# A change to a kernel

A Trainium2 kernel in raw Bass. Each change is traced through the code before it is run; then its result is given, and at the end why.

## The inputs

From the reference program:

~~~python
D_MODEL = 1024
BATCH = 1
SEQ = 512
DEPTH = 2
PLE_DIM = 256
HEAD_DIM = 64
SB_WIDTH = D_MODEL // 4
SB_HEADS = SB_WIDTH // HEAD_DIM
MLA_WIDTH = D_MODEL // 2
MLA_HEADS = MLA_WIDTH // HEAD_DIM
MLA_NOPE_DIM = 64
MLA_ROPE_DIM = 32
MLA_V_DIM = HEAD_DIM
MLA_Q_RANK = 384
MLA_KV_RANK = 256
CONV_WIDTH = D_MODEL // 4
CONV_K = 3
MIX_WIDTH = SB_WIDTH + MLA_WIDTH + CONV_WIDTH
IN_SIZES = (SB_WIDTH, SB_WIDTH, SB_WIDTH,
            MLA_Q_RANK, MLA_KV_RANK, MLA_ROPE_DIM,
            CONV_WIDTH, CONV_WIDTH, CONV_WIDTH)
IN_WIDTH = sum(IN_SIZES)
D_FF = 2816
Q_BLOCK = 128
ROPE_BASE = 10000.0
EPS = 1e-6
NEG_INF = -1e30
N_HEADS_A = 12
N_KV_A = 4
IDX_HEADS = 8
IDX_DIM = 64
IDX_ROPE_DIM = 32
TOPK_MAX = 256
DIL_PATTERNS = ((128, 1), (512, 4), (2048, 16))
HEADS_PER_DIL = 4
N_MEM_HEADS = 4
MEM_TOKENS = 256
D_FF_2 = ((8 * D_MODEL // 3 + 255) // 256) * 256
BLK = 128
ROPE_THETA = 10000.0
NEG = -1e30
A_IN = sum(A_SIZES)
B_IN = sum(B_SIZES)
def setup_inputs(seed=0):
    out = dict(first_inputs(seed))
    for name, value in second_inputs(seed + 1).items():
        if name != "x":
            out[name + "_2"] = value
    return out
def setup_inputs(seed=0):
    import zlib
    import numpy as np
    out = dict(_drawn_inputs(seed))
    spreads = {}
    factors = {'g_mla_q': 6.565,
     'g_mla_kv': 4.512,
     'g_ple_pre': 3.488,
     'l0_norm_mix_2': 7.922,
     'l0_norm_mem_2': 8.0,
     'l0_norm_ffn_2': 7.766,
     'l1_norm_mix_2': 8.0,
     'l1_norm_mem_2': 22.373,
     'l1_norm_ffn_2': 21.551}
    for name, (base, spread) in spreads.items():
        noise = np.random.default_rng([zlib.crc32(name.encode()), seed]).standard_normal(out[name].shape)
        drawn = base * np.exp(spread * noise) if base else spread * noise
        out[name] = __import__('jax').numpy.asarray(drawn.astype(out[name].dtype))
    for name, factor in factors.items():
        out[name] = (out[name] * factor).astype(out[name].dtype)
    return out
~~~

## The kernel

This version passes the check below. Parts that the changes do not touch are left out, as marked.

~~~python
from contextlib import ExitStack, contextmanager
from dataclasses import dataclass
import numpy as np
import concourse.bass as bass
from concourse import mybir
P = 128
D, S, DEPTH = 1024, 512, 2
KD = D // P
QB = S // P
PLE = 256
HD = 64
FF = 2816
KF = FF // P
# ... lines 14 to 26 left out
TILES = 8
# ... lines 28 to 31 left out
HALF = S // 2
HALF_K = KD // 2
EARLY_M = 4
EARLY_PIECES = 12
UP_PIECES, DOWN_PIECES = 2 * PLAIN, EARLY_PIECES + 3 * (KD - EARLY_M)
FFN_PIECES = UP_PIECES + DOWN_PIECES
FFNS = 2 * DEPTH + 2
RING = 4
# ... lines 40 to 46 left out
W_FFN0, W_MIX1, W_FFN1, W_FINAL, W_MEM0, W_MEM1, W_FIRST = range(0, 56, 8)
W_INV = 56
NW = W_INV + 3
C_ID, C_TRI, C_ONEN, C_PMLA, C_PFULL, C_PIDX = range(0, 6 * P, P)
# ... lines 51 to 57 left out
LOG_EXP = "natural_log_exp_and_others"
# ... lines 59 to 76 left out
    def full(self, s, k=1):
        self.items[s.name] = self.items.get(s.name, 0) + k
        return self._value(s) + self.credit.get(s.name, 0)
# ... lines 80 to 98 left out
def program(nc, A, trips):
# ... lines 100 to 106 left out
    def sb(name, shape, dt=F32, offset=None):
        n = int(np.prod(shape[1:])) * (2 if dt == BF16 else 4)
        o = region(-(-n // 32) * 32) if offset is None else offset
        return nc.alloc_sbuf_tensor_at(name, list(shape), dt, offset=o)
    KB, LINE = 1024, 128
    X = sb("X", [P, KD, S])
    HHo, HLo = region(16 * KB), region(16 * KB)
    HH = sb("HH", [P, KD, S], F32R, offset=HHo)
    HL = sb("HL", [P, KD, S], F32R, offset=HLo)
    slot_at = [region(8 * KB) for _ in range(RING)]
    RS = sb("RS", [P, S])
    RYo = region(2 * KB)
    RY = sb("RY", [P, S], offset=RYo)
    YSS = sb("YSS", [P, S])
# ... lines 121 to 128 left out
    Y = sb("Y", [P, KD, S], offset=Yo)
# ... lines 130 to 133 left out
    VALL = sb("VALL", [P, DEPTH * NV + NW])
# ... lines 135 to 146 left out
    raw = [sb(f"raw{j}", [P, TILES * P], offset=o) for j, o in enumerate(slot_at)]
    WL = [sb(f"WL{j}", [P, TILES * P], F32R, offset=o) for j, o in enumerate(slot_at)]
    WH = [sb(f"WH{j}", [P, TILES * P], F32R, offset=o + 4 * KB) for j, o in enumerate(slot_at)]
    HID = sb("HID", [P, KF, S], offset=ar)
    HIDL = sb("HIDL", [P, KF, S], F32R, offset=ar)
# ... lines 152 to 170 left out
    VT = sb("VT", [P, 3, QB, 4 * HD], offset=ar + 76 * KB)
# ... lines 172 to 177 left out
    XM = sb("XM", [P, 2, QB, 2 * 4 * QB], offset=ar + 44 * KB + 1856)
# ... lines 179 to 181 left out
    OL = {"dil": sb("OLb", [P, KD // 2, S], F32R, offset=ar + 64 * KB), "mla": HL}
    OL["dsa"] = sb("OLa", [P, KD, S], F32R, offset=ar + 24 * KB)
    OH["mem_dil"], OL["mem_dil"] = OH["dil"], OL["dil"]
    PH = sb("PH", [P, 2, S], F32R, offset=HHo + 12 * KB)
    PL = sb("PL", [P, 2, S], F32R, offset=HLo + 12 * KB)
    PRAW = sb("PRAW", [P, 2, S], offset=HLo + 8 * KB)
# ... lines 188 to 193 stand in the diff
    SBE = [sb("SBE0", [P, 2, S], offset=SQo), sb("SBE1", [P, 2, S], offset=ar + 52 * KB)]
    SBL = sb("SBL", [P, 2, 10 * P], offset=Yo)
    SBW = sb("SBW", [P, 2, 10 * P], offset=HHo + 4 * KB)
    POSI = sb("POSI", [P, S], I32, offset=HLo)
    POSF = sb("POSF", [P, S], offset=HLo + 2 * KB)
    ARG = sb("ARG", [P, 2, S], offset=HLo + 4 * KB)
    newF = sb("newF", [P, 2, S], offset=HHo)
# ... lines 201 to 207 stand in the diff
        return ctx.enter_context(nc.semaphore(name))
    landed = [sem(f"w_landed{j}") for j in range(RING + 4)]
    a_in, c_in, b_in, a2_in, d_in, ac_in = map(sem, ("a_in", "c_in", "b_in", "a2_in", "d_in", "ac_in"))
    sum_ready, part_hi, part_lo, part_used = map(sem, ("sum_ready", "part_hi", "part_lo", "part_used"))
    seeded, left_read, quad_scaled, quad_silu, quad_done = map(sem, ("seeded", "left_read", "quad_scaled", "quad_silu", "quad_done"))
# ... lines 213 to 219 stand in the diff
    vec_in, cf_in, consts_in = sem("vec_in"), sem("cf_in"), sem("consts_in")
    consts_ok = sem("consts_ok")
    dve_step = sem("dve_step")
    act_step = sem("act_step")
    x_ready, x_held = sem("x_ready"), sem("x_held")
    hh_ready, hl_ready = sem("hh_ready"), sem("hl_ready")
    sq_ready, sq_used = sem("sq_ready"), sem("sq_used", 2)
    xs_ready, xsum_ready = sem("xs_ready"), sem("xsum_ready")
    xms_ready = sem("xms_ready")
    rs_ready, ry_ready = sem("rs_ready"), sem("ry_ready")
    ysq_ready, yss_step, out_free = sem("ysq_ready"), sem("yss_step"), sem("out_free", 2)
    ms_ready = sem("ms_ready")
    half_out, half_sq, half_ms, half_ry = map(sem, ("half_out", "half_sq", "half_ms", "half_ry"))
# ... lines 233 to 239 stand in the diff
    sbo_ready = sem("sbo_ready")
    cv_ready = sem("cv_ready")
# ... lines 242 to 247 left out
    s_ready, nm_ready, p_exp, p_norm, pt_ready, pv_done = map(sem, ("s_ready", "nm_ready", "p_exp", "p_norm", "pt_ready", "pv_done"))
    pt_done = sem("pt_done", 2)
    part_done = sem("part_done")
    lg_ready, lr_ready, lr_used = sem("lg_ready"), sem("lr_ready"), sem("lr_used", 4)
# ... lines 252 to 258 stand in the diff
    pos_in, tab_saved = sem("pos_in"), sem("tab_saved")
    tab_arg, tab_ok = sem("tab_arg"), sem("tab_ok")
    out_done = sem("out_done")
    saved = {k: nc.dram_tensor(f"table_{k}", (P, 2, S), F32, kind="Internal").ap() for k in "FI"}
    ident, tri, onen = cf[:, C_ID:C_ID + P], cf[:, C_TRI:C_TRI + P], cf[:, C_ONEN:C_ONEN + P]
    W_AT = DEPTH * NV
    w_col = lambda c: VALL[:, W_AT + c:W_AT + c + 1]
# ... lines 266 to 336 left out
    def heads_out(t, bank, which, group):
        end, size, c, b = out_groups(which)[group]
        if b is None:
            return t[which][:, c], bank
        return t[which][:, c:c + 3, b * P:(b + 1) * P], bank[:, 0:3 * P].rearrange("p (c n) -> p c n", c=3)
    def ended_group(which, pairs_done):
        ends = [g[0] for g in out_groups(which)]
# ... lines 344 to 350 stand in the diff
        return (PA, PB)[(pair + (which == "mla")) % 2]
    def score_bank(which, i):
# ... lines 353 to 386 left out
        if which in ("mem_dsa", "mem_dil"):
# ... lines 388 to 393 left out
    PART_SLOTS = (8, 0, 1, 9, 2, 10, 3)
# ... lines 395 to 426 left out
    def _(sp):
        n = Counts(sp, credit, trips)
        turn = 0
        def load(j, lag, into=landed):
            v = n.room(piece_used)
            sp.wait_ge(piece_used, v + (AHEAD - lag))
            sp.dma_start(raw[j][:], A["w"][bass.ds(v - 1, 1)].rearrange("a p n -> p (a n)")).then_inc(into[j], 16)
        def ring(pieces, lag=RING):
            nonlocal turn
            for _ in range(pieces):
                load(turn % RING, lag)
                turn += 1
        def rounds(pieces):
            with n.loop(pieces // RING):
                ring(RING)
        def border():
            ring(RING)
            load(RING, RING + 1)
            load(RING + 1, RING + 2)
# ... lines 446 to 456 stand in the diff
                load(SPARE, 3)
                used = (2, 3, 5)
            else:
                ring(RING + 2)
# ... lines 461 to 463 left out
            plain = n.now(piece_used) - UP_PIECES
            a, c, b, a2 = (raw[slots[i]][:] for i in (0, 1, 3, 4))
            v = n.room(pair_index)
            sp.wait_ge(piece_used, plain + used[0])
            part(a, v, 0, a_in)
            sp.wait_ge(piece_used, plain + used[1])
            part(c, v, 1, c_in)
            sp.wait_ge(piece_used, plain + used[2])
# ... lines 472 to 474 left out
            with n.loop(PAIRS - 1):
                v = n.room(pair_index)
                sp.wait_ge(part_used, n.full(part_used))
                part(a, v, 0, a_in)
                sp.wait_ge(part_lo, n.full(part_lo, 4))
                n.full(part_lo, PRODUCTS - 4)
                part(DX, v, 2, d_in)
                sp.wait_ge(part_used, n.full(part_used))
                part(c, v, 1, c_in)
                sp.wait_ge(part_used, n.full(part_used, 2))
                part(b, v, 3, b_in)
                sp.wait_ge(part_used, n.full(part_used))
# ... lines 487 to 489 left out
            turn = 0
            for j, products in enumerate((2, 1, 2, 2)):
                sp.wait_ge(part_used, n.full(part_used, products))
                sp.nop(nofuse=True)
                load(j, RING, down_in)
# ... lines 495 to 502 stand in the diff
            rounds(KD)
            ffn()
# ... lines 505 to 508 left out
        ffn(False)
        rounds(IN_DIL + 4 + KD // 2)
        ffn(False)
        for k in range(KD):
            sp.wait_ge(yb_ready, DEPTH * KD + k + 1)
            sp.dma_start(A["out"][k], Y[:, k]).then_inc(out_done, 16)
        sp.wait_ge(out_done, 16 * KD)
    @block.gpsimd
    def _(pool):
        n = Counts(pool, credit, trips)
        pool.memset(zero[:], 0.0).then_inc(w_hi, 1)
        pool.wait_ge(w_hi, n.full(w_hi))
        turn = 0
        def split(j, tiles):
            w = tiles * P
            pool.wait_ge(landed[j], n.full(landed[j], 16))
            pool.tensor_tensor(WH[j][:, 0:w], raw[j][:, 0:w], zero[:, 0:1].broadcast_to([P, w]), ALU.subtract).then_inc(w_hi, 1)
            pool.wait_ge(w_hi, n.full(w_hi))
            pool.tensor_tensor(WL[j][:, 0:w], raw[j][:, 0:w], WH[j][:, 0:w], ALU.subtract).then_inc(w_split, 1)
        def ring(pieces, tiles=TILES):
            nonlocal turn
            for _ in range(pieces):
                split(turn % RING, tiles)
                turn += 1
# ... lines 533 to 535 left out
        def border():
            ring(RING)
            pool.wait_ge(hl_ready, n.full(hl_ready, 6))
# ... lines 539 to 541 left out
        def add_to(slot, v, j, s):
            pool.dma_start(raw[slot][:], A["ws"][bass.ds((v - 1) * 4 + j, 1)].rearrange("a p n -> p (a n)"), accum_op=ALU.add).then_inc(s, 16)
        def sums(slots, first):
# ... lines 545 to 547 left out
            pool.tensor_tensor(raw[slots[1]][:], raw[slots[1]][:], DX, ALU.add).then_inc(sum_ready, 1)
            pool.wait_ge(sum_ready, n.full(sum_ready))
            if not first:
                pool.wait_ge(part_used, n.full(part_used, 3))
            pool.wait_ge(a_in, n.full(a_in, 16))
            pool.tensor_tensor(raw[slots[2]][:], raw[slots[1]][:], raw[slots[0]][:], ALU.add).then_inc(sum_ready, 1)
            pool.wait_ge(sum_ready, n.full(sum_ready))
            if not first:
                pool.wait_ge(part_used, n.full(part_used, 3))
                n.full(part_used)
            pool.wait_ge(b_in, n.full(b_in, 16))
            pool.tensor_tensor(raw[slots[5]][:], raw[slots[2]][:], raw[slots[3]][:], ALU.add).then_inc(sum_ready, 1)
            n.full(sum_ready)
# ... lines 561 to 571 stand in the diff
                split(SPARE + 1, TILES)
                split(RING - 1, TILES)
                split(SPARE, TILES)
                pool.wait_ge(piece_used, n.full(piece_used, 4))
                n.full(piece_used, FFN_PIECES - 4)
            else:
                n.full(hl_ready, KD)
                ring(RING + 2)
                split(SPARE, TILES)
                split(SPARE + 1, TILES)
                pool.wait_ge(piece_used, n.full(piece_used, 6))
                n.full(piece_used, FFN_PIECES - 6)
            sums(slots, True)
            with n.loop(PAIRS - 1):
# ... lines 586 to 593 stand in the diff
            rounds(KD)
            n.full(piece_used, IN_A + MH + KD)
            ffn()
            n.full(piece_used, 2 + KD)
            ring(RING)
            split(RING, TILES)
            split(RING + 1, TILES)
            n.full(hl_ready, KD)
            ring(RING)
        border()
        rounds(12)
        pool.wait_ge(ch_ready, n.now(ch_ready) + DEPTH * (KQ + KKV) + KD)
        for half in (slice(0, 4), slice(4, 8)):
            pool.tensor_tensor(NL[:, half], NRAW[:, half], NH[:, half], ALU.subtract).then_inc(cl_ready, 4)
# ... lines 608 to 620 left out
    def _(pe):
        n = Counts(pe, credit, trips)
        pe.sem_inc(piece_used, AHEAD)
        taken = 0
        def next_slot():
            nonlocal taken
            taken += 1
            return (taken - 1) % RING
        def piece(slot, out, hi, lo, tiles, start=True, stop=True, cols=(0, P), first_tile=0, done=piece_used):
            for t in range(tiles):
# ... lines 631 to 633 left out
                mm = pe.matmul(out, WH[slot][:, w], lo[:, t], start=False, stop=stop and t == tiles - 1)
            if done is not None:
                mm.then_inc(done, 1)
        def chunk_high(slot, out, k, skip=False):
            w = slice(k * P, (k + 1) * P)
            pe.matmul(out, WH[slot][:, w], HH[:, k], start=k == 0, stop=False, skip_group_check=skip)
            pe.matmul(out, WL[slot][:, w], HH[:, k], start=False, stop=False, skip_group_check=skip)
        def chunk_low(slot, out, k, skip=False):
            mm = pe.matmul(out, WH[slot][:, k * P:(k + 1) * P], HL[:, k], start=False, stop=k == KD - 1, skip_group_check=skip)
            if k == KD - 1:
                mm.then_inc(piece_used, 1)
# ... lines 645 to 648 left out
        def first_four(outs, fill=0):
# ... lines 650 to 672 left out
        def first_four_by_halves(outs):
# ... lines 674 to 706 left out
            for k in range(2, KD):
                pe.wait_ge(hh_ready, n.full(hh_ready))
# ... lines 709 to 712 left out
                pe.wait_ge(hl_ready, n.full(hl_ready))
# ... lines 714 to 717 left out
        def first_two_by_chunk(outs):
            two = [(next_slot(), out) for out in outs]
            pe.wait_ge(w_split, n.full(w_split, 2))
            for k in range(KD):
                pe.wait_ge(hh_ready, n.full(hh_ready))
                for slot, out in two:
                    chunk_high(slot, out, k)
                pe.wait_ge(hl_ready, n.full(hl_ready))
                for slot, out in two:
                    chunk_low(slot, out, k)
        def whole(out, slot=None):
            slot = next_slot() if slot is None else slot
            pe.wait_ge(w_split, n.full(w_split))
            piece(slot, out, HH, HL, KD)
        def whole_around_mean_square(out, slot):
            pe.wait_ge(w_split, n.full(w_split))
# ... lines 734 to 753 stand in the diff
                pe.wait_ge(part_lo, n.full(part_lo, 2 if i == 3 else 1))
            slot = slots[i]
            for half in range(2):
                o = out[:, tokens_of(half)]
                for k in range(HALF_K):
                    w = slice((half * HALF_K + k) * P, (half * HALF_K + k + 1) * P)
                    pe.matmul(o, WH[slot][:, w], hi[:, k], start=start and half == 0 and k == 0, stop=False, skip_group_check=True)
                    pe.matmul(o, WL[slot][:, w], hi[:, k], start=False, stop=False, skip_group_check=True)
                    mm = pe.matmul(o, WH[slot][:, w], lo[:, k], start=False, stop=half == 1 and k == HALF_K - 1, skip_group_check=True)
            mm.then_inc(part_used, 1)
        def pair(p, slots, first=False):
            def sums_split():
                if first:
# ... lines 767 to 784 left out
        def ffn(normed=True, first=False, after_heads=False, by_halves=False):
            nonlocal taken
            slots = PART_SLOTS
            assert taken % RING == 0
            if normed:
                outs = (gate_bank(0), up_bank(0), gate_bank(1), up_bank(1))
                if first:
                    first_by_piece(outs)
                elif after_heads:
                    first_four_by_halves(outs)
                else:
                    first_four(outs, BORDER_FILL)
# ... lines 797 to 801 left out
                if first:
                    keep_clock(MS_Y, S)
                elif after_heads:
# ... lines 805 to 811 stand in the diff
                    whole(up_bank(m))
                pe.wait_ge(gu_free, n.room(gu_free))
# ... lines 814 to 817 left out
            pair(0, slots, first=True)
            pe.wait_ge(gu_free, n.room(gu_free))
            pair(1, slots)
            with n.loop((PAIRS - 3) // 2):
                for p in range(2):
                    pe.wait_ge(quad_done, n.full(quad_done, 4))
                    pair(p, slots)
# ... lines 825 to 829 left out
            for ks in EARLY_K:
                pe.wait_ge(down_lo, n.full(down_lo))
                slot = next_slot()
                for j, k in enumerate(ks):
                    pe.wait_ge(hid_ready, hid + k + 1)
                    for m in range(EARLY_M):
# ... lines 836 to 838 left out
                        mm = pe.matmul(down_bank(m), WH[slot][:, w], HIDL[:, k], start=False, stop=k == KF - 1)
                mm.then_inc(piece_used, 1)
            pe.wait_ge(quad_done, n.full(quad_done, 4))
            for m in range(KD):
# ... lines 843 to 847 left out
                for q, tiles in enumerate(DOWN):
                    pe.wait_ge(down_lo, n.full(down_lo))
                    if by_halves and m == KD - 1:
                        slot, hi, lo = next_slot(), HIDH[:, 8 * q:], HIDL[:, 8 * q:]
                        mm = half_piece(slot, 0, hi, lo, range(tiles), q == 0, q == 2)
                        if q == 2:
                            mm.then_inc(half_out, 1)
                        mm = half_piece(slot, 1, hi, lo, range(tiles), q == 0, q == 2, q == 2)
# ... lines 856 to 860 left out
        def half_piece(slot, half, hi, lo, order, start=True, stop=True, mean_square=False, late={}):
            out, tokens = LAST[half], tokens_of(half)
            for i, t in enumerate(order):
# ... lines 864 to 870 left out
                mm = pe.matmul(out, WH[slot][:, w], lo[:, t, tokens], start=False, stop=stop and i == len(order) - 1)
# ... lines 872 to 972 left out
        def stick_breaking_and_latent_heads():
# ... lines 974 to 986 left out
            def r(i):
                c, b, x = SB_UNITS[i]
                pe.wait_ge(zsp_ready, n.full(zsp_ready))
                for k in range(b, QB):
                    o = sb_bank(i)[:, (k - b) * P:]
                    at = slice(sb_at(k), sb_at(k) + sb_w(k))
                    mm = pe.matmul(o, tri if k == b else onen, SBL[:, x, at], start=False, stop=k == QB - 1, skip_group_check=True)
                mm.then_inc(e_ready, 1)
            def pv(c):
                pe.wait_ge(w_ready, w_base + 2 * QB * (c + 1))
                pe.wait_ge(vt_done, n.now(vt_done))
                for b in range(QB):
                    for x in range(2):
                        h = 2 * c + x
                        mm = pe.matmul(PD[64 * x:64 * x + 64, c, b * P:S], VT[:, 0, b, h * HD:(h + 1) * HD],
# ... lines 1002 to 1052 left out
        def turn(which):
# ... lines 1054 to 1056 left out
        def rotate(ropes, first=0):
# ... lines 1058 to 1060 left out
        def dil_scores():
# ... lines 1062 to 1065 left out
            for j, (c, b) in enumerate(DIL_PAIRS):
# ... lines 1067 to 1077 left out
                for x in range(2):
                    pe.matmul(dil_bank(j, x)[:, dil_first(b):2 * P], identb[:], mb[:, M_BAND + dil_first(b):M_CAUSAL + P],
                              start=False, stop=True, skip_group_check=True)
                    mm = pe.matmul(dil_bank(j, x)[:, 2 * P:S], identb[:], mb[:, M_CAUSAL:M_DIL16 + P],
# ... lines 1082 to 1085 left out
        def dil_exchange():
            pe.wait_ge(xm_ready, n.full(xm_ready))
            for layout, at in ((0, E_TO_STEP), (1, E_TO_BLOCK)):
                mm = pe.matmul(MS_X[:, layout * P:(layout + 1) * P], exch[:, at:at + P], XM[:, layout].rearrange("p r n -> p (r n)"),
                               start=layout == 0, stop=layout == 1, skip_group_check=True)
            mm.then_inc(x_got, 1)
        def dil_weigh():
            base, out_base = n.now(pt_done), n.now(ol_ready)
            turns, weighed = 0, 0
            for j in range(len(DIL_PAIRS) + 2):
# ... lines 1096 to 1104 left out
                if j >= 2:
# ... lines 1106 to 1111 left out
                    for i in sorted(range(len(blocks)), key=lambda i: (blocks[i][1], blocks[i][0])):
# ... lines 1113 to 1115 left out
                        mm = pe.matmul(PD[64 * x:64 * x + 64, c, cols], v, PRT["dil"][:, at:at + P], start=b == 0 and k == 1,
# ... lines 1117 to 1120 left out
        def attend(which, last_sums=None):
# ... lines 1122 to 1127 left out
            def scores(j):
# ... lines 1129 to 1139 left out
                for s in range(last + 1):
                    for x, (h, q, segs, values, cols) in enumerate(pairs[j]):
                        qa, key, mask, at_mask, at_key, w = (q, *segs[s]) if q is not None else segs[s]
                        mm = pe.matmul(score_bank(which, 2 * j + x)[:, at_key:at_key + w], qa, key, start=s == 0,
                                       stop=s == last and mask is None, skip_group_check=True)
                for x, (h, q, segs, values, cols) in enumerate(pairs[j]):
                    for seg in segs:
                        mask, at_mask = seg[-4], seg[-3]
                        if mask is not None:
                            mm = pe.matmul(score_bank(which, 2 * j + x)[:, at_mask:at_mask + mask.shape[-1]], identb[:], mask,
# ... lines 1150 to 1163 left out
            def weigh(j):
# ... lines 1165 to 1174 left out
                for b in range(blocks):
                    for x, (h, q, segs, values, cols) in enumerate(pairs[j]):
                        o = PD[64 * x:64 * x + 64, group % 2, cols]
                        mm = pe.matmul(o, values[b], turned(which, j, x * blocks + b), start=b == 0, stop=b == blocks - 1,
# ... lines 1179 to 1197 left out
        def heads_piece(which, slot, out, first_tile=0, done=piece_used):
            order, late = OUT_ORDER[which]
            for i, t in enumerate(order):
# ... lines 1201 to 1205 left out
                mm = pe.matmul(out, WH[slot][:, w], OL[which][:, t], start=False, stop=t == order[-1])
            mm.then_inc(done, 1)
        def out_projection(which, normed=True):
# ... lines 1209 to 1239 left out
        def project_dsa():
# ... lines 1241 to 1288 left out
                if p - INDEX < 8:
                    rotate_chunk(p - INDEX)
# ... lines 1291 to 1297 stand in the diff
            ropes = rope_list("dil")
            for p in range(4, IN_DIL):
# ... lines 1300 to 1305 left out
        def memory_heads():
            pe.wait_ge(ch_ready, n.full(ch_ready, KD))
            pe.wait_ge(cl_ready, n.full(cl_ready, KD))
            for c in range(4):
                pe.wait_ge(pj_done, n.room(pj_done))
                pe.wait_ge(w_split, n.full(w_split))
                piece(next_slot(), PA[:, c % 2, 0:MEM], NH, NL, KD)
        for layer in range(DEPTH):
# ... lines 1314 to 1326 left out
        for kind in ("dsa", "dil"):
# ... lines 1328 to 1341 left out
            else:
                pe.wait_ge(pt_done, n.now(pt_done))
                for m in range(KD):
                    output_room(False)
                    if m % 2 == 0:
                        pe.wait_ge(w_split, n.full(w_split))
# ... lines 1348 to 1354 stand in the diff
        def load(dst, src, s):
            act.dma_start(dst, src).then_inc(s, 16)
# ... lines 1357 to 1363 stand in the diff
        def tables_for(what):
            act.nop(nofuse=True)
            if what == LOG_EXP:
                act.preload_act_table_set(what)
            else:
                act.preload_act_table(what)
        def rstd(src, out, size, ready, extra=0.0, w=S):
            act.activation(out[:, 0:w], src[:, 0:w], ACT.Ln, scale=-1.0 / size, bias=epsc[:, 0:1]).then_inc(act_step, 1)
            act.wait_ge(act_step, n.full(act_step))
            act.activation(out[:, 0:w], out[:, 0:w], ACT.Exp, scale=-0.5, bias=0.0 if not extra else lnsc[:, 0:1]).then_inc(ready, 1)
        def embed(m):
            done = piece_used if m % 4 == 3 else part_done
            act.wait_ge(done, n.full(done))
            act.activation(PROJ[:, m], em_bank(m), ACT.Copy).then_inc(em_done, 1)
        def full(k, gain):
            act.activation(BF[:, k], X[:, k], ACT.Copy, scale=gain(k)).then_inc(bf_ready, 1)
        def pre_norm(gain, embedding=False, plain=False, before_ffn=False, down_high=None):
            for k in range(KD):
                if down_high is not None and k in DOWN_AHEAD:
                    down_high(DOWN_AHEAD[k])
                act.wait_ge(x_ready, n.full(x_ready))
                if gain is not None:
# ... lines 1386 to 1398 stand in the diff
            for k in range(KD):
                if k % 2 == 0:
                    act.wait_ge(x_in[k // 2], 16)
                if k >= 4:
                    act.wait_ge(hl_ready, k - 3)
                act.activation(x_bank(k), X[:, k], ACT.Copy).then_inc(x_held, 1)
                act.activation(HH[:, k], X[:, k], ACT.Copy, scale=gain(k)).then_inc(hh_ready, 1)
            for k in range(KD):
                act.activation(Y[:, k], X[:, k], ACT.Square).then_inc(xs_ready, 1)
            for k in range(KD):
                full(k, gain)
            act.wait_ge(xms_ready, n.full(xms_ready))
            rstd(MS_X, RS, D, rs_ready)
        def residual_by_halves(gain, pieces, before_ffn=False):
            first, second = tokens_of(0), tokens_of(1)
            def high_half(k, tokens, s):
                act.activation(HH[:, k, tokens], X[:, k, tokens], ACT.Copy, scale=gain(k)).then_inc(s, 1)
            def square(k):
                act.activation(Y[:, k], X[:, k], ACT.Square).then_inc(xs_ready, 1)
# ... lines 1418 to 1421 left out
            act.activation(SQ[:, 1, second], LAST[1], ACT.Square).then_inc(ysq_ready, 1)
# ... lines 1423 to 1444 left out
        def residual(gain, embedding=False, before_ffn=False):
# ... lines 1446 to 1458 left out
        def ffn(normed=True, layer=None):
            tables_for(ACT.Silu)
            slots = PART_SLOTS
# ... lines 1462 to 1671 left out
        def attend(which):
# ... lines 1673 to 1685 left out
            def copy_turned(j):
                nonlocal turns
                slots = turned_slots(which)
                if j >= slots:
                    act.wait_ge(pv_done, used_base + j - slots + 1)
                if which == "mla" and j == 1:
                    act.wait_ge(ol_ready, low_base + 4)
                for g, m in groups(pair_blocks(pairs[j])):
                    at = j % slots * 2 * S + g * P
                    act.wait_ge(pt_ready, n.full(pt_ready))
                    act.activation(PRT[which][:, at:at + m * P], PC[:, turns % 2, 0:m * P], ACT.Copy).then_inc(pt_done, 1)
                    turns += 1
            for j in range(len(pairs) + late + weighed_late):
# ... lines 1699 to 1707 left out
                group = ended_group(which, finished)
                if group is not None:
                    act.wait_ge(pv_done, used_base + finished)
# ... lines 1711 to 1716 stand in the diff
        for at_layer[0] in range(DEPTH):
            ffn()
            residual_by_halves(lambda k: v_col(V_PRE_MIX + k), 3)
            n.full(piece_used, IN_A)
            act.wait_ge(pj_done, n.full(pj_done, 6))
            squares([PROJ[:, C_CQ + c] for c in range(KQ)], MS_Y, QR, RY, extra=1.0)
            squares([PROJ[:, C_CQ + KQ + c] for c in range(KKV)], MS_X, KVR, YSS)
            for c in range(KQ + KKV):
                act.activation(CH[:, c], PROJ[:, C_CQ + c], ACT.Copy, scale=v_col(V_MQ + c)).then_inc(ch_ready, 1)
# ... lines 1726 to 1736 left out
            for m in range(KD + 1):
# ... lines 1738 to 1741 left out
                if m > 0:
                    act.wait_ge(yb_ready, n.full(yb_ready))
# ... lines 1744 to 1750 left out
        for kind in ("dsa", "dil"):
# ... lines 1752 to 1759 left out
            def memory_high(k):
                gain = w_col((W_MEM0 if kind == "dsa" else W_MEM1) + k)
# ... lines 1762 to 1793 left out
    def _(dve):
# ... lines 1795 to 1827 left out
        def residual_by_halves(post, gain, scratch):
# ... lines 1829 to 1860 left out
            for k in range(2, KD):
# ... lines 1862 to 1869 left out
                dve.tensor_tensor(X[:, k], X[:, k], scratch, ALU.add).then_inc(x_ready, 1)
# ... lines 1871 to 1873 left out
            low_part(KD - 1, gain)
            add_pair_of_squares(6, 2)
            dve.wait_ge(dve_step, n.now(dve_step))
            dve.tensor_tensor(Y[:, 0], Y[:, 0], Y[:, 1], ALU.add).then_inc(xsum_ready, 1)
        def add_pair_of_squares(at, more):
            dve.wait_ge(xs_ready, n.full(xs_ready, more))
            dve.wait_ge(dve_step, n.now(dve_step))
            dve.tensor_tensor(Y[:, 0:2], Y[:, 0:2], Y[:, at:at + 2], ALU.add).then_inc(dve_step, 1)
            n.full(dve_step)
        def sum_squares():
            dve.wait_ge(xs_ready, n.full(xs_ready, KD))
            step(dve.tensor_tensor(Y[:, 0:4], Y[:, 0:4], Y[:, 4:8], ALU.add))
            step(dve.tensor_tensor(Y[:, 0:2], Y[:, 0:2], Y[:, 2:4], ALU.add))
# ... lines 1887 to 1899 stand in the diff
                    ins.then_inc(xsum_ready, 1)
            def low_and_square(k):
                if gain is not None:
                    low_part(k, gain)
                sum_square(k)
            for m in range(KD):
                if down_low is not None and m in DOWN_AHEAD:
                    down_low(DOWN_AHEAD[m])
                if early_bank is not None and m < EARLY_M:
# ... lines 1909 to 1915 left out
                dve.tensor_tensor(X[:, m], X[:, m], bank, ALU.add).then_inc(x_ready, 1)
# ... lines 1917 to 1920 left out
        def add_squares(m):
            dve.wait_ge(ysq_ready, n.full(ysq_ready, 2 if m == 1 else 1))
            dve.tensor_tensor(YSS[:], SQ[:, 0] if m == 1 else YSS[:], SQ[:, m % 2], ALU.add).then_inc(yss_step, 1)
            dve.wait_ge(yss_step, n.full(yss_step))
        def ffn(normed=True, embedding=False):
            dve.wait_ge(rs_ready, n.full(rs_ready))
            slots = PART_SLOTS
# ... lines 1928 to 1958 left out
            def scale(bank, half, sign):
                by = RS[:, tokens_of(half)].unsqueeze(1).broadcast_to([P, 2, HALF])
# ... lines 1961 to 2129 left out
        def low_of(src, c, which="mla"):
# ... lines 2131 to 2151 left out
        def turn(ropes, bank=None, first=0):
# ... lines 2153 to 2164 left out
        def attend(which, steps=None):
# ... lines 2166 to 2318 left out
        def selection_steps(count):
            nonlocal selected
            for _ in range(min(count, len(SELECTION) - selected)):
                selection_step(*SELECTION[selected])
                selected += 1
        def angle(inv, tab, t):
            x, y = ARG[:, 0], ARG[:, 1]
            quarter, shift = ((0.25, np.pi / 2), (0.0, 0.0))[t]
            step(dve.tensor_scalar(x, POSF[:], w_col(W_INV + inv), None, ALU.mult))
            step(dve.tensor_scalar(y, x, 1.0 / TWO_PI, quarter, ALU.mult, ALU.add))
            step(dve.tensor_scalar(y, y, ROUND, None, ALU.add))
            step(dve.tensor_scalar(y, y, ROUND, None, ALU.subtract))
            for part in (PI_A, PI_B, PI_C):
                step(dve.scalar_tensor_tensor(out=x, in0=y, scalar=-part, in1=x, op0=ALU.mult, op1=ALU.add))
# ... lines 2333 to 2339 stand in the diff
            dve.wait_ge(hh_ready, n.full(hh_ready))
            dve.scalar_tensor_tensor(out=HL[:, k], in0=x_bank(k), scalar=w_col(W_FIRST + k), in1=HH[:, k],
                                     op0=ALU.mult, op1=ALU.subtract).then_inc(hl_ready, 1)
            n.full(hl_ready)
# ... lines 2344 to 2351 left out
        for layer in range(DEPTH):
# ... lines 2353 to 2389 left out
        for kind in ("dsa", "dil"):
# ... lines 2391 to 2430 left out
            else:
# ... lines 2432 to 2441 left out
                for p in range(8, IN_DIL):
                    take(kind, p)
                    g, c = p // 6, p % 6
                    if g < 3 and c >= 4:
                        turn(ropes[4 * g + 2 * (c - 4):4 * g + 2 * (c - 4) + 2])
# ... lines 2447 to 2453 left out
                dil_rest()
            plain_residual((1, 1) if kind == "dsa" else (0, 1), lambda k: w_col((W_FFN0 if kind == "dsa" else W_FFN1) + k))
# ... lines 2456 to 2464 stand in the diff
    cf[k, C_ID + k] = 1
    cf[:, C_TRI:C_TRI + P] = -(k[:, None] >= k[None, :]).astype(np.float32)
    cf[:, C_ONEN:C_ONEN + P] = -1
    inv = np.zeros((P, 3), np.float32)
    for col, (c, starts, half) in enumerate(((C_PMLA, (0, 32, 64, 96), ROPE // 2), (C_PFULL, (0, 64), HD // 2), (C_PIDX, (0, 64), 16))):
# ... lines 2470 to 2489 left out
def weight_stream(a):
# ... lines 2491 to 2500 left out
    def ffn(gate, up, down):
        nonlocal ffns
        for m in range(PLAIN):
            put(tiles(gate, m))
            put(tiles(up, m))
        for p in range(PAIRS):
            m = PLAIN + p
            for j, (block, k) in enumerate(((m, 0), (m + PAIRS, 0), (m + PAIRS, HALF_K), (m, HALF_K))):
                for half, w in enumerate((gate, up)):
                    pairs[ffns, p, j, :, half * HALF_K:(half + 1) * HALF_K] = tiles(w, block)[:, k:k + HALF_K]
        ffns += 1
        early = [tiles(down, m) for m in range(EARLY_M)]
        for ks in [(0,)] + [(k, k + 1) for k in range(1, KF - 1, 2)] + [(KF - 1,)]:
            put(*[t[:, k:k + 1] for k in ks for t in early])
        for m in range(EARLY_M, KD):
            t = tiles(down, m)
            for q in range(3):
                put(t[:, 8 * q:8 * q + DOWN[q]])
# ... lines 2519 to 2596 left out
def build(nc, arrays, trips):
    A = {k: nc.dram_tensor(f"in_{k}", v.shape, mybir.dt.from_np(v.dtype), kind="ExternalInput").ap() for k, v in arrays.items()}
    A["out"] = nc.dram_tensor("out_0", (KD, P, S), F32, kind="ExternalOutput").ap()
# ... lines 2600 to 2605 left out
    for _ in range(2):
# ... lines 2607 to 2611 left out
~~~

## The check

Each version is built for the chip and then run in the instruction-level simulator with its race detector on. The run must end, and the outputs must be finite and agree with the reference within bounds. A version can fail by a data race, a semaphore race, a deadlock, NaN or inf, wrong values, a read of memory that it has not written, or a refusal by the build. The simulator fills memory that was never written with NaN and refuses most reads of bytes that still belong to an earlier tile.

## Change 1, to the kernel above

~~~diff
--- before.py
+++ after.py
@@ -188,6 +188,7 @@
     NRAW = sb("NRAW", [P, KD, MEM], offset=Yo)
     PR = sb("PR", [P, 8 * S], offset=Yo)
     PR2 = sb("PR2", [P, 8 * S], offset=HLo)
+    SCALED = sb("SCALED", [P, KD, S], offset=HLo)
     PRM = sb("PRM", [P, 8 * MEM], offset=SQo)
     PRT = {"mla": sb("PRTa", [P, 4 * S], offset=SQo)}
     PRT["dsa"] = PRT["dil"] = PRT["mem_dil"] = sb("PRTb", [P, 8 * S], offset=HHo)
@@ -201,7 +202,7 @@
     newI = sb("newI", [P, 2, S], offset=HHo + 4 * KB)
     PA, PB, PC, PD = (ctx.enter_context(nc.psum_tensor(f"ps{x}", [P, 2, S], F32)) for x in "ABCD")
     MS_Y, MS_X = PD[:, 0], PD[:, 1]
-    x_square = lambda k: Y[:, 0] if k == 0 else (PA[:, 1], MS_Y)[k % 2]
+    x_square = lambda k: Y[:, 0] if k == 0 else YSS[:] if k == KD - 1 else (PA[:, 1], MS_Y)[k % 2]
     credit = {}
     def sem(name, start=0):
         credit[name] = start
@@ -213,7 +214,7 @@
     down_in = [sem(f"down_in{j}") for j in range(RING)]
     down_hi, down_lo = sem("down_hi"), sem("down_lo")
     bf_ready, tf_ready, th_ready, tl_ready = map(sem, ("bf_ready", "tf_ready", "th_ready", "tl_ready"))
-    w_hi = sem("w_hi")
+    w_hi, warm, first_hi, first_lo = map(sem, ("w_hi", "warm", "first_hi", "first_lo"))
     w_split = sem("w_split")
     piece_used = sem("piece_used", AHEAD)
     x_in = [sem(f"x_in{k}") for k in range(4)]
@@ -233,7 +234,7 @@
     half_x, half_hh, half_hl = map(sem, ("half_x", "half_hh", "half_hl"))
     gs_ready, sg_ready, hidh_ready, hid_ready = map(sem, ("gs_ready", "sg_ready", "hidh_ready", "hid_ready"))
     gu_free = sem("gu_free")
-    yb_ready = sem("yb_ready")
+    yb_ready, final_scaled = sem("yb_ready"), sem("final_scaled")
     pj_done = sem("pj_done", 2)
     vt_ready, vt_done = sem("vt_ready"), sem("vt_done", 2)
     z_ready, zl_ready, zsp_ready, e_ready, w_ready = map(sem, ("z_ready", "zl_ready", "zsp_ready", "e_ready", "w_ready"))
@@ -252,7 +253,7 @@
     sel_ready, mask_ready = sem("sel_ready"), sem("mask_ready")
     xm_ready, x_got, x_taken, xd_ready, xe_ready = map(sem, ("xm_ready", "x_got", "x_taken", "xd_ready", "xe_ready"))
     dil_norm = sem("dil_norm")
-    qs_taken = sem("qs_taken")
+    qs_taken, last_square = sem("qs_taken"), sem("last_square")
     p_in, p_ready = sem("p_in"), sem("p_ready")
     em_done = sem("em_done")
     mem_in, late_in = sem("mem_in"), sem("late_in")
@@ -344,7 +345,8 @@
         return ends.index(pairs_done) if pairs_done in ends else None
     def ahead_of(which):
         return 2, 3, 1 if which == "mla" else 2
-    BORDER_FILL = 3 * S
+    BORDER_FILL, WARM = 3 * S, 4
+    OUT_STEPS = ((0, 2), (2, 2), (4, 2), (6, 1), (7, 1))
     START_FILL = {"dsa": 2 * S}
     EXCHANGE_FILL = 2 * S
     def score_banks(which, pair):
@@ -446,11 +448,17 @@
             ring(RING, RING + 2)
         def part(to, v, j, s):
             sp.dma_start(to, A["ws"][bass.ds((v - 1) * 4 + j, 1)].rearrange("a p n -> p (a n)")).then_inc(s, 16)
-        def ffn(normed=True):
+        def ffn(normed=True, first=False):
             nonlocal turn
             slots = PART_SLOTS
             if normed:
-                ring(RING)
+                if first:
+                    ring(1)
+                    for k in (2, 6):
+                        sp.dma_start(X[:, k:k + 2], A["x"][:, k:k + 2]).then_inc(x_in[k // 2], 16)
+                    ring(RING - 1)
+                else:
+                    ring(RING)
                 load(SPARE, RING + 1)
                 load(SPARE + 1, RING + 2)
                 load(RING - 1, 3)
@@ -495,8 +503,8 @@
             with n.loop(DOWN_PIECES // RING - 1):
                 for j in range(RING):
                     load(j, RING, down_in)
-        for _ in range(DEPTH):
-            ffn()
+        for layer in range(DEPTH):
+            ffn(first=layer == 0)
             border()
             rounds(8)
             rounds(MH)
@@ -561,11 +569,14 @@
             pool.wait_ge(a2_in, n.full(a2_in, 16))
             add_to(slots[4], v, 1, ac_in)
             n.full(ac_in, 16)
-        def ffn(normed=True):
+        def ffn(normed=True, first=False):
             nonlocal turn
             slots = PART_SLOTS
             if normed:
-                ring(RING)
+                if first:
+                    n.full(landed[0], 16)
+                    turn = 1
+                ring(RING - turn)
                 pool.wait_ge(hl_ready, n.full(hl_ready, 6))
                 n.full(hl_ready, 2)
                 split(SPARE, TILES)
@@ -586,8 +597,8 @@
                 sums(slots, False)
             n.full(part_used, PRODUCTS)
             turn = 0
-        for _ in range(DEPTH):
-            ffn()
+        for layer in range(DEPTH):
+            ffn(first=layer == 0)
             border()
             rounds(12)
             rounds(MH, KQ + KKV)
@@ -734,20 +745,39 @@
             piece(slot, out, HH, HL, KD // 2, stop=False, done=None)
             mean_square_x()
             piece(slot, out, HH[:, KD // 2:], HL[:, KD // 2:], KD // 2, start=False, first_tile=KD // 2)
-        def mean_square_x():
+        def mean_square_x(plain=False):
             pe.wait_ge(cf_in, 16)
             pe.wait_ge(xsum_ready, n.full(xsum_ready))
-            pe.matmul(MS_X, onen, Y[:, 0], start=True, stop=True).then_inc(xms_ready, 1)
+            mm = pe.matmul(MS_X, onen, Y[:, 0], start=True, stop=not plain)
+            if plain:
+                pe.wait_ge(last_square, n.full(last_square))
+                mm = pe.matmul(MS_X, onen, YSS[:], start=False, stop=True)
+            mm.then_inc(xms_ready, 1)
         def first_by_piece(outs):
-            for i, out in enumerate(outs):
-                slot = next_slot()
+            slots = [next_slot() for _ in outs]
+            def second(k):
+                if k == 0:
+                    pe.wait_ge(w_split, n.full(w_split))
+                chunk_high(slots[1], outs[1], k)
+                chunk_low(slots[1], outs[1], k)
+            pe.wait_ge(warm, 1)
+            for _ in range(WARM):
+                pe.matmul(PB[:, 1], YSS[:, 0:P], YSS[:], start=True, stop=True)
+            pe.wait_ge(first_lo, 1)
+            pe.wait_ge(w_split, n.full(w_split))
+            for k in range(KD):
+                pe.wait_ge(hh_ready, n.full(hh_ready))
+                chunk_high(slots[0], outs[0], k)
+                if k >= 3:
+                    second(k - 3)
+                pe.wait_ge(hl_ready, n.full(hl_ready))
+                chunk_low(slots[0], outs[0], k)
+            for k in range(KD - 3, KD):
+                second(k)
+            for slot, out in zip(slots[2:], outs[2:]):
                 pe.wait_ge(w_split, n.full(w_split))
                 for k in range(KD):
-                    if i == 0:
-                        pe.wait_ge(hh_ready, n.full(hh_ready))
                     chunk_high(slot, out, k)
-                    if i == 0:
-                        pe.wait_ge(hl_ready, n.full(hl_ready))
                     chunk_low(slot, out, k)
         def product(i, slots, out, start, hi, lo):
             if i != 6:
@@ -805,7 +835,7 @@
                     pe.matmul(MS_Y, identb[:], mb[:], start=True, stop=True)
             else:
                 first_two_by_chunk((gate_bank(0), up_bank(0)))
-                mean_square_x()
+                mean_square_x(plain=True)
                 pe.matmul(MS_Y, identb[:], mb[:], start=True, stop=True)
                 for m in (1, 2):
                     whole(gate_bank(m))
@@ -1291,7 +1321,7 @@
             pe.wait_ge(lr_used, used + len(LOGITS))
         def project_dil():
             first_two_by_chunk((PB[:, 0], PB[:, 1]))
-            mean_square_x()
+            mean_square_x(plain=True)
             whole(PA[:, 0])
             whole(PA[:, 1])
             n.room(pj_done, 4)
@@ -1348,7 +1378,7 @@
                         held = next_slot()
                     heads_piece("dil", held, PC[:, m % 2], 4 * (m % 2), piece_used if m % 2 else part_done)
             ffn(False)
-        mean_square_x()
+        mean_square_x(plain=True)
     @block.scalar
     def _(act):
         n = Counts(act, credit, trips)
@@ -1357,7 +1387,7 @@
         act.sem_inc(out_free, 2)
         act.sem_inc(vt_done, 2)
         load(VALL[:], A["vec"], vec_in)
-        for k in range(0, KD, 2):
+        for k in (0, 4):
             load(X[:, k:k + 2], A["x"][:, k:k + 2], x_in[k // 2])
         load(cf[:], A["cf"], cf_in)
         load(MRAW[:], A["mask"], consts_in)
@@ -1386,13 +1416,14 @@
                     act.activation(HH[:, k], X[:, k], ACT.Copy, scale=gain(k)).then_inc(hh_ready, 1)
                 if plain and 3 <= k:
                     act.wait_ge(qs_taken, n.full(qs_taken))
-                act.activation(x_square(k) if plain else Y[:, k], X[:, k], ACT.Square).then_inc(xs_ready, 1)
+                act.activation(x_square(k) if plain else Y[:, k], X[:, k], ACT.Square).then_inc(
+                    last_square if plain and k == KD - 1 else xs_ready, 1)
+                if plain and gain is None:
+                    act.activation(SCALED[:, k], X[:, k], ACT.Copy, scale=w_col(W_FINAL + k)).then_inc(final_scaled, 1)
                 if before_ffn:
                     full(k, gain)
                 if embedding and k + 2 < KD:
                     embed(k + 2)
-            if plain:
-                n.full(qs_taken)
             act.wait_ge(xms_ready, n.full(xms_ready))
             rstd(MS_X, RS, D, rs_ready)
         def input_norm(gain):
@@ -1711,6 +1742,9 @@
                     out, bank = heads_out(OH, PD[:, group % 2], which, group)
                     act.activation(out, bank, ACT.Copy).then_inc(oh_ready, 1)
             n.full(pv_done, len(pairs))
+        tables_for(LOG_EXP)
+        act.wait_ge(landed[0], n.full(landed[0], 16))
+        act.activation(WH[0][:], raw[0][:], ACT.Copy).then_inc(first_hi, 1)
         act.wait_ge(vec_in, 16)
         act.wait_ge(consts_ok, 1)
         input_norm(lambda k: w_col(W_FIRST + k))
@@ -1887,13 +1921,15 @@
             dve.tensor_tensor(Y[:, 0], Y[:, 0], Y[:, 1], ALU.add).then_inc(xsum_ready, 1)
         def plain_residual(per, gain, early_bank=None, down_low=None):
             def sum_square(k):
+                if k == KD - 1:
+                    return
                 dve.wait_ge(xs_ready, n.full(xs_ready))
                 if k == 0:
                     return
                 if k > 1:
                     dve.wait_ge(qs_taken, n.now(qs_taken))
                 ins = dve.tensor_tensor(Y[:, 0], Y[:, 0], x_square(k), ALU.add)
-                if k < KD - 1:
+                if k < KD - 2:
                     ins.then_inc(qs_taken, 1)
                     n.full(qs_taken)
                 else:
@@ -2333,7 +2369,11 @@
             step(dve.tensor_scalar(x, x, float(shift), 3.14159250, ALU.add, ALU.min))
             dve.tensor_scalar(tab[:, t], x, -3.14159250, None, ALU.max).then_inc(tab_arg, 1)
             dve.wait_ge(tab_arg, n.full(tab_arg))
+        dve.memset(YSS[:], 0.0).then_inc(warm, 1)
         dve.memset(epsc[:], EPS).then_inc(consts_ok, 1)
+        dve.wait_ge(first_hi, 1)
+        dve.tensor_tensor(WL[0][:], raw[0][:], WH[0][:], ALU.subtract).then_inc(first_lo, 1)
+        dve.sem_inc(w_split, 1)
         dve.wait_ge(vec_in, 16)
         for k in range(KD):
             dve.wait_ge(x_held, n.full(x_held))
@@ -2456,9 +2496,10 @@
             down_low = ffn(False)
             plain_residual((3, 3), (lambda k: w_col(W_MIX1 + k)) if kind == "dsa" else None, down_bank, down_low)
         dve.wait_ge(rs_ready, n.full(rs_ready))
-        for k in range(KD):
-            dve.scalar_tensor_tensor(out=Y[:, k], in0=X[:, k], scalar=w_col(W_FINAL + k), in1=RS[:],
-                                     op0=ALU.mult, op1=ALU.mult).then_inc(yb_ready, 1)
+        dve.wait_ge(final_scaled, n.full(final_scaled, KD))
+        for k, w in OUT_STEPS:
+            by = RS[:].unsqueeze(1).broadcast_to([P, w, S])
+            dve.tensor_tensor(Y[:, k:k + w], SCALED[:, k:k + w], by, ALU.mult).then_inc(yb_ready, w)
 def constants():
     cf = np.zeros((P, NC_F), np.float32)
     k = np.arange(P)
~~~

### Trace

1. The hunks, in order.
 - SCALED is a new 16 KiB view at HLo, over HL. `x_square(7)` becomes YSS.
 - New semaphores: warm, first_hi, first_lo, final_scaled, last_square.
 - WARM and OUT_STEPS are added.
 - SP `ffn(first)` loads slot 0, then X[2:4] and X[6:8], then slots 1 to 3.
 - Pool `ffn(first)` drops slot 0, and `ring(RING)` becomes `ring(RING - turn)`. The SP and Pool layer loops pass `first=layer == 0`.
 - PE: the plain mean square becomes two matmuls, and `first_by_piece` is interleaved and has a warm-up.
 - ACT: fewer X loads, the last square on another semaphore, SCALED copies, and the high part of slot 0.
 - DVE: `sum_square` stops one chunk earlier, YSS memset, low part of slot 0, `sem_inc(w_split, 1)`, and grouped output multiplies.

2. X loads. ACT now loads k=0 and 4 into x_in[0] and x_in[2]. SP loads k=2 and 6 into x_in[1] and x_in[3]. Each semaphore still gets one 16, and ACT waits `x_in[k // 2], 16`. All eight chunks are covered.

3. Slot 0 at start. ACT waits for landed[0] at 16 and writes WH[0]. DVE waits first_hi and writes WL[0], which overlays raw[0] element for element. PE waits first_lo, an engine-attached increment. SP's next slot-0 load needs PE's piece_used, so it follows both reads. Pool counts landed[0] with `n.full(landed[0], 16)`, so its next slot-0 wait asks for 32. The data of slot 0 is ordered.

4. w_split at start. Pool increments it after slots 1, 2 and 3, and DVE adds one by `dve.sem_inc`. Does a wait meet the wrong data? PE's wait for 1 can be met by either engine, but first_lo already covers slot 0. The wait for 2 needs DVE plus Pool's first, or two from Pool; slot 1 is split either way. The same holds for 3 and 4. The data is safe, but two unordered engines can meet one wait, which stays a possible semaphore race.

5. `first_by_piece`. At k=3 `second(0)` waits for slot 1; at k=7 it runs `second(4)`, and the tail runs 5, 6, 7. All eight chunks of slot 1 are used. Slot 0's k=7 low matmul raises piece_used before slot 1's, so the order of releases holds. The warm-up reads YSS after its memset, and PB[:, 1] is overwritten by a later start=True if used.

6. Plain residual counts. ACT squares k=0..6 into xs_ready (7) and k=7 into last_square (1). DVE waits xs_ready for k=0..6. It increments qs_taken at k=1..5, five times, and xsum_ready at k=6. ACT waits qs_taken at k=3..7, five times, so the removed trailing `n.full(qs_taken)` balances. PE adds onen times Y[:, 0] and onen times YSS in one group. The sum is complete.

7. The output. SCALED[:, k] is X times W_FINAL, and DVE multiplies by RS. yb_ready gains 2+2+2+1+1 = 8, matching SP's waits for each k+1. After a 2-step both chunks are written, so a wait for the first is satisfied late but correctly. HL's last FFN inputs were consumed before the down product that raises x_ready. No fault is seen there.

8. Pool's ring. `ring` does `split(turn % RING, tiles)` and `turn += 1`; turn is never reduced modulo RING there. In the first FFN turn is set to 1, `ring(3)` splits slots 1, 2, 3, and turn is 4. At the end of that FFN `turn = 0`. Is turn 0 at the next normed call?

9. Following it in layer 0: `border()` calls `ring(RING)`, so turn reaches at least 4. Then come `rounds(12)`, `rounds(MH, KQ + KKV)` and `rounds(KD)`, followed by a count and `ffn()`. The body of Pool's `rounds` is left out (three lines). Its SP counterpart is a loop around `ring(RING)`, traced once per call, adding 4 to turn. On that reading turn is at least 12 at this `ffn()`; even a reset hidden in `border` would be followed by three more additions. No printed line between resets it.

10. The second FFN has first=False, so `ring(RING - turn)` is `ring(4 - 12)` or lower. `range` of a negative number is empty, so slots 0 to 3 are not split. The old line was `ring(RING)` with four splits. SP still executes `ring(RING)` and loads four pieces, and PE still takes four slots.

11. Consequence. Pool passes `hl_ready`, then splits SPARE and SPARE + 1. `split(RING - 1)` finds the initial load of slot 3 landed and takes it for the later one. The next `split(SPARE)` needs a second SPARE load, which SP issues only after PE raises piece_used. Pool can therefore give three w_split increments before PE progress, where the four starting pieces need four. If PE asks for all four first, it stops with Pool and SP. If it asks for fewer, the spare increments let it through early, but w_split stays four short, so a later wait starves.

12. The early-release case also has a data race in it. WL[0] shares raw[0]'s bytes, and no Pool wait on landed[0] then orders SP's load before PE's read. The waits inside `first_four_by_halves` and `first_four` are left out, so which case holds cannot be settled there.

13. Ranking. Missing splits in the second normed FFN rule out a correct finish on every schedule, given the ring reading of `rounds`. The expected first report is a hang, PE waiting on w_split and Pool on a piece that never lands. A race on slot 0 or raw[0] is the nearest rival, and the start's two-engine w_split increments are another possibility.

Verdict before the run: it deadlocks (chance of passing: 5 in 100).

### Result

The version failed with a semaphore race.

~~~text
SemaphoreRace: Pool (I-1610) increments semaphore 137:w_split from 1 to 2 and is not ordered after PE (I-2723)'s wait for it >= 1, which can be met by DVE (I-23205) (incremented it to 1) and also by this update: on hardware the wait may pass after either.
~~~

## Trying a fix

Step 4 found it: DVE (I-23205) is `dve.sem_inc(w_split, 1)`, Pool (I-1610) is a `split`, and PE (I-2723) can pass its first wait on 137:w_split after either. Slot 0 needs only `first_lo`. The patch also mends `ring(RING - turn)` from steps 8 to 10.

~~~diff
--- before.py
+++ after.py
@@ -577,5 +577,5 @@
                     n.full(landed[0], 16)
                     turn = 1
-                ring(RING - turn)
+                ring(RING - 1 if first else RING)
                 pool.wait_ge(hl_ready, n.full(hl_ready, 6))
                 n.full(hl_ready, 2)
@@ -765,5 +765,4 @@
                 pe.matmul(PB[:, 1], YSS[:, 0:P], YSS[:], start=True, stop=True)
             pe.wait_ge(first_lo, 1)
-            pe.wait_ge(w_split, n.full(w_split))
             for k in range(KD):
                 pe.wait_ge(hh_ready, n.full(hh_ready))
@@ -2374,5 +2373,4 @@
         dve.wait_ge(first_hi, 1)
         dve.tensor_tensor(WL[0][:], raw[0][:], WH[0][:], ALU.subtract).then_inc(first_lo, 1)
-        dve.sem_inc(w_split, 1)
         dve.wait_ge(vec_in, 16)
         for k in range(KD):
~~~

Only Pool now raises `w_split`. PE drops one wait and its count together, so its waits for 1, 2 and 3 belong to slots 1, 2 and 3, while `first_lo` orders slot 0. Later normed FFNs again split four slots. The risks are a left-out absolute `w_split` count and a bank clash: `first_by_piece` writes its second bank and PB[:, 1] earlier, while the mapping of `x_bank` is left out. Chance of passing: 77 in 100.

The patched version passed the check.

The pass confirms that the `w_split` race is gone and bears out no chip behaviour, as the patched version was not run on a chip. The patch cures the fault and keeps slot 0's early split on ACT and DVE. The `ring` edit had no run of its own. The bank clash that the forecast feared did not show.

## Why change 1 failed

An increment that a wait did not count is safe when it is ordered after the wait, or after the increments that the wait counted. It races when it is ordered after neither and can also meet the wait in place of a counted one. Before the change Pool alone made these increments, each behind the last. For this wait only the checker objects: `first_lo` is attached to the DVE `tensor_tensor`, and a count of n holds at least n - 1 Pool splits. No chip run shows it.

The trace in hindsight. Step 4 had the fault: "two unordered engines can meet one wait, which stays a possible semaphore race". It proved the data safe and then left the checker's rule as a possibility, though a semaphore race is a listed way to fail. Step 13 ranked it last. The printed order should have reversed that: the wait stands in `first_by_piece`, in the first FFN, while the hang of steps 8 to 11 needs the second normed FFN, later in layer 0. Pool's split is ordered neither after PE's wait nor after DVE's increment, so the race holds on every schedule.

Steps 8 to 10 describe a separate fault, `ring(RING - turn)` with `turn` grown by earlier rings. Its outcome was not run. The patched version does not have it: it uses `ring(RING - 1 if first else RING)`. The race of step 12 hangs on that same expression and was likewise not run.

To carry over. When a change moves one of a semaphore's increments to a second engine, check whether any wait can be met by either engine while the other's update is ordered neither after that wait nor after the increments that the wait counted. Such a pair fails this check even where another semaphore already guards the data, and it ranks above a fault met later.
